# A change to a kernel

A Trainium2 kernel in Tile. Each change is traced through the code before it is run; then its result is given, and at the end why.

## The inputs

From the reference program:

~~~python
D_MODEL = 1024
BATCH = 1
SEQ = 256
DEPTH = 2
N_A_LAYERS = DEPTH // 2
N_B_LAYERS = DEPTH - N_A_LAYERS
EPS = 1e-6
NEG_INF = -1e30
ROPE_THETA = 10000.0
GLA_HEADS = 4
GLA_DK = D_MODEL // (2 * GLA_HEADS)
GLA_DV = D_MODEL // GLA_HEADS
GLA_GATE_RANK = 16
GLA_TAU = 16.0
GLA_CHUNK = 64
GLA_IN = 2 * GLA_HEADS * GLA_DK + 2 * GLA_HEADS * GLA_DV + GLA_GATE_RANK
NSA_HEADS = 16
NSA_KV_HEADS = 4
NSA_GROUP = NSA_HEADS // NSA_KV_HEADS
NSA_HEAD_DIM = D_MODEL // NSA_HEADS
CMP_BLOCK = 32
CMP_STRIDE = 16
CMP_HIDDEN = 4 * NSA_HEAD_DIM
SEL_BLOCK = 64
SEL_TOPK = 16
WINDOW = 512
NSA_QCHUNK = 32
NSA_IN = NSA_HEADS * NSA_HEAD_DIM + 3 * NSA_HEADS
NSA_KV_OUT = 6 * NSA_KV_HEADS * NSA_HEAD_DIM
FORCE_SCORE = 1e4
FFN_DIM = 2816
CONV_WIDTH = 3
gather_blocks = jax.vmap(jax.vmap(lambda blocks, ix: blocks[ix]))
DEPTH_2 = 1
CHUNK = 64
N_META = 16
D_MIX = D_MODEL
M_HEADS = 4
M_HEAD_DIM = (D_MIX // 2) // M_HEADS
M_WIDTH = M_HEADS * M_HEAD_DIM
CONV_W = 4
F_HEADS = 8
def setup_inputs(seed=0):
    out = dict(first_inputs(seed))
    for name, value in second_inputs(seed + 1).items():
        if name != "x":
            out[name + "_2"] = value
    return out
def setup_inputs(seed=0):
    import zlib
    import numpy as np
    out = dict(_drawn_inputs(seed))
    spreads = {}
    factors = {'gla_norm': 3.693,
     'kv_norm': 8.0,
     'cmp_pe_k': 8.0,
     'cmp_pe_v': 6.925,
     'norm_mix_2': 4.118,
     'b_igate_2': 64.0,
     'm_out_norm_2': 21.805,
     'f_q_norm_2': 8.0,
     'f_k_norm_2': 8.0,
     'norm_ffn_2': 22.996}
    for name, (base, spread) in spreads.items():
        noise = np.random.default_rng([zlib.crc32(name.encode()), seed]).standard_normal(out[name].shape)
        drawn = base * np.exp(spread * noise) if base else spread * noise
        out[name] = __import__('jax').numpy.asarray(drawn.astype(out[name].dtype))
    for name, factor in factors.items():
        out[name] = (out[name] * factor).astype(out[name].dtype)
    return out
~~~

## The kernel

This version passes the check below. Parts that the changes do not touch are left out, as marked.

~~~python
from contextlib import ExitStack
import concourse.bass as bass
import concourse.tile as tile
from concourse import mybir
F32 = mybir.dt.float32
F32R = mybir.dt.float32r
BF = mybir.dt.bfloat16
I32 = mybir.dt.int32
U32 = mybir.dt.uint32
AF = mybir.ActivationFunctionType
ALU = mybir.AluOpType
AX = mybir.AxisListType.X
PSUM = bass.MemoryType.PSUM
D = 1024
KT = 8
T = 256
NMETA = 16
L2 = T + NMETA
FF = 2816
NF = FF // 128
EPS = 1e-6
NEG = -1e30
class Pack:
    def __init__(self):
        self.parts, self.at, self.n = [], {}, 0
    def add(self, name, a):
        import numpy as np
        a = np.asarray(a, dtype=np.float32).reshape(128, -1)
        self.at[name] = (self.n, self.n + a.shape[1])
        self.n += a.shape[1]
        self.parts.append(a)
# ... lines 32 to 36 left out
MASKED = (16, 8, 4, 2, 1)
def prep(inp):
# ... lines 39 to 48 left out
        return np.ascontiguousarray(w.reshape(k // 256, 2, 128, f // 512, 512).transpose(3, 0, 2, 1, 4)).reshape(f // 512 * (k // 256), 128, 1024)
    A = {}
# ... lines 51 to 57 stand in the diff
        P0.add(f"conv{l}", cw.reshape(4, 2, NF, 128).transpose(3, 2, 1, 0))
    A["c0"] = P0.array()
    w = g["gla_w_in"][0]
    wa = np.concatenate([w[:, 3072:3088], z((D, 112), w.dtype)], axis=1)
# ... lines 62 to 64 left out
    A["gla_o"] = tunits(g["gla_w_o"][0])
    PG = Pack()
# ... lines 67 to 84 left out
    PN = Pack()
    half = 32
    inv = (np.float32(10000.0) ** (-np.arange(half, dtype=np.float32) / np.float32(half))).astype(np.float32)
    ang = np.arange(T, dtype=np.float32)[None, :] * inv[:, None]
    PN.add("cos", np.tile(np.cos(ang), (4, 1)))
    PN.add("sin", np.tile(np.sin(ang), (4, 1)))
# ... lines 91 to 120 left out
    PM = Pack()
# ... lines 122 to 139 left out
    A["p_v"] = g["peer_v_2"][0].reshape(128, 128, D)
    at = {"c0": P0.at, "cg": PG.at, "cn": PN.at, "cm": PM.at}
    A["x"] = g["x"].reshape(T, D)
    return A, at
# ... lines 144 to 149 stand in the diff
        self.k = 0
        self.bg = []
        self.ctiles = {}
        self.right = None
        self.wp = self.pool("w")
# ... lines 155 to 160 stand in the diff
        self.k += 1
        kw = {}
        if tag:
            kw["tag"] = tag
        if bufs:
            kw["bufs"] = bufs
        return pool.tile(shape, dt, name=f"{tag or 'v'}_{self.k}", **kw)
    def ps(self):
        self.k += 1
        return self.pp.tile([128, 512], F32, name=f"ps_{self.k}", tag="ps")
# ... lines 171 to 175 left out
    def cc(self, what, src="c0"):
        a, b = self.at[src][what]
        return self.ctiles[src][:, a:b]
    def tick(self, n=1):
        for _ in range(n):
            while self.bg:
                try:
                    next(self.bg[0])
                    break
                except StopIteration:
                    self.bg.pop(0)
    def drain(self):
        while self.bg:
            self.tick()
    def unit(self, ap):
        nc = self.nc
        raw = self.t(self.wp, [128, 1024], F32, tag="raw", bufs=self.RAW)
        nc.sync.dma_start(raw, ap)
        hi = self.t(self.wp, [128, 1024], F32R, tag="whi", bufs=self.SPL)
        nc.scalar.activation(hi, raw, AF.Copy)
        lo = self.t(self.wp, [128, 1024], F32R, tag="wlo", bufs=self.SPL)
        nc.vector.tensor_sub(lo, raw, hi.bitcast(F32))
        return hi, lo
    def split(self, hi, lo, src):
        self.nc.scalar.activation(hi, src, AF.Copy)
        self.nc.vector.tensor_sub(lo, src, hi.bitcast(F32))
    def mm3(self, o, lh, ll, rh, rl, first, last):
        nc = self.nc
        nc.tensor.matmul(o, lh, rh, start=first, stop=False)
        nc.tensor.matmul(o, lh, rl, start=False, stop=False)
        nc.tensor.matmul(o, ll, rh, start=False, stop=last)
    def unit_w(self, ap, xh, xl, n, o):
        hi, lo = self.unit(ap)
        for k in range(KT):
            s = slice(k * 128, (k + 1) * 128)
            self.mm3(o, hi[:, s], lo[:, s], xh[:, k, :n], xl[:, k, :n], k == 0, k == KT - 1)
    def gemm_w(self, units, xh, xl, n, evac, per=1):
        p = None
        for i in range(units.shape[0]):
            if i % per == 0:
                p = self.ps()
            self.unit_w(units[i], xh, xl, n, p[:, (i % per) * n:(i % per) * n + n])
            self.tick()
            if i % per == per - 1:
                evac(i // per, p)
    def gemm_t(self, units, xh, xl, tt, evac):
        for g in range(units.shape[0] // 4):
            ps = [self.ps() for _ in tt]
            for u in range(4):
                hi, lo = self.unit(units[4 * g + u])
                for j in range(2):
                    k = 2 * u + j
                    s = slice(512 * j, 512 * j + 512)
                    for o, (a, _) in zip(ps, tt):
                        a = slice(a, a + 128)
# ... lines 231 to 236 stand in the diff
        y = self.t(pool, [rows, n], tag=f"ny{n}", bufs=2)
        q = self.t(pool, [rows, n], tag=f"nq{n}", bufs=2)
        nc.vector.tensor_scalar(v, v, scale, EPS, op0=ALU.mult, op1=ALU.add)
        yi, vi = y.bitcast(I32), v.bitcast(I32)
        nc.vector.tensor_scalar(yi, vi, 1, None, op0=ALU.logical_shift_right)
        nc.vector.tensor_scalar(yi, yi, -1, 1597463007, op0=ALU.mult, op1=ALU.add)
        for _ in range(3):
            nc.vector.tensor_mul(q, y, y)
            nc.vector.scalar_tensor_tensor(q, q, -0.5, v, op0=ALU.mult, op1=ALU.mult)
            nc.vector.scalar_tensor_tensor(y, q, 1.5, y, op0=ALU.add, op1=ALU.mult)
        return y
    def open_right(self, gains, extra=()):
        self.right = ExitStack()
        self.rp = self.pool(f"right{self.k}", self.right, "right")
        self.gains = {}
        for g in gains:
            t = self.gains[g] = self.t(self.rp, [128, D])
            i = GAINS.index(g)
            self.nc.scalar.dma_start(t, self.A["gains"][i:i + 1].to_broadcast([128, D]))
    def close_right(self):
        self.right.close()
    def xt(self, pool=None, n=T, tag="xt"):
        return [self.t(pool or self.ap, [128, KT, n], F32R, tag=tag + c, bufs=1) for c in "hl"]
    def turn_half(self, xn, hi, lo, k, at):
        p = self.ps()
        for j in range(4):
            self.nc.tensor.transpose(p[:, j * 128:(j + 1) * 128], xn[:, j * 128:(j + 1) * 128], self.ident)
        src = p.rearrange("p (k t) -> p k t", k=4)
        self.split(hi[:, k:k + 4, at:at + 128], lo[:, k:k + 4, at:at + 128], src)
# ... lines 266 to 357 stand in the diff
        for t in range(2):
            for g in range(2):
# ... lines 360 to 366 stand in the diff
            for g in range(2):
                nrm.stat(t, g)
            nrm.start(t)
            for g in range(2):
                nrm.turn(t, g)
    def gla(self):
        nc = self.nc
        with ExitStack() as es:
# ... lines 375 to 380 left out
            xh, xl = self.xh, self.xl
# ... lines 382 to 390 left out
            levels = (128, 64, 32) + MASKED
            E = {}
            bf = b.rearrange("p h t -> p (h t)")
            kf = qk[:, 0].rearrange("p h t -> p (h t)")
            qf = qk[:, 1].rearrange("p h t -> p (h t)")
            def view(a, m):
                return a.rearrange("p (n u m) -> p n u m", u=2, m=m)
            def decays():
                z = self.t(sp, [128, 4, T])
                mn = self.t(sp, [128, 4, T])
                for h2 in range(2):
                    pz = self.ps()
                    for j in range(2):
# ... lines 404 to 407 left out
                        nc.vector.tensor_scalar(mn[:, h], zs, ba[:, h:h + 1], 0.0, op0=ALU.add, op1=ALU.min)
                nc.scalar.activation(z, z, AF.Exp, scale=-1.0)
                nc.scalar.activation(z, z, AF.Ln, bias=1.0)
                nc.vector.tensor_sub(z, mn, z)
# ... lines 412 to 426 stand in the diff
                    self.bg.append(decays())
                    return
                w, h = divmod(i - 1, 4)
                if w == 0:
                    nc.scalar.activation(qk[:, 0, h], p[:, :T], AF.Copy)
                else:
                    nc.scalar.activation(qk[:, 1, h], p[:, :T], AF.Copy, scale=128.0 ** -0.5)
# ... lines 434 to 436 left out
            self.drain()
# ... lines 438 to 440 left out
            oh, ol = self.xt(sp)
            ss = self.t(sp, [128, 8])
            def products(m):
# ... lines 444 to 464 left out
                else:
                    mask = self.cc(f"m{m}", "cg") if m else self.ident
                    for t in range(2):
                        p = self.ps()
                        for h in range(4):
                            s = slice(t * 128, t * 128 + 128)
                            nc.tensor.matmul(p[:, h * 128:(h + 1) * 128], kk[:, h, s], qq[:, h, s], start=True, stop=True)
                        nc.vector.copy_predicated(att[:, t * 4:t * 4 + 4], mask[:, None, :].bitcast(U32).to_broadcast([128, 4, 128]),
# ... lines 473 to 482 stand in the diff
                    prev = m
                    yield
# ... lines 485 to 487 left out
                for t in range(2):
                    for h2 in range(2):
                        p = po[t, h2] = self.ps()
                        for j in range(2):
# ... lines 492 to 494 left out
                                nc.tensor.matmul(o, attx[:, h], v[:, 0, h * 256:(h + 1) * 256], start=True, stop=False)
                            nc.tensor.matmul(o, att[:, t * 4 + h], v[:, t, h * 256:(h + 1) * 256], start=not t, stop=True)
# ... lines 497 to 503 stand in the diff
                        nc.vector.scalar_tensor_tensor(on[:, t, s], po[t, h // 2][:, (h % 2) * 256:(h % 2 + 1) * 256], r[:, t * 4 + h:t * 4 + h + 1],
                                                       gg[:, s], op0=ALU.mult, op1=ALU.mult)
                    yield
                for t in range(2):
                    nc.vector.tensor_mul(on[:, t, :512], on[:, t, :512], rg[:, t, :512])
                    self.turn_half(on[:, t, :512], oh, ol, 0, t * 128)
                    yield
            def evac_b(g, ps):
                for t in range(2):
                    s = slice((g % 2) * 512, (g % 2) * 512 + 512)
                    if g < 2:
                        nc.scalar.activation(v[:, t, s], ps[t], AF.Copy)
                    else:
                        nc.scalar.activation(rg[:, t, s], ps[t], AF.Silu)
            self.bg.append(attention())
            self.gemm_t(self.A["gla_b"], xh, xl, self.TT, evac_b)
            self.drain()
            for t in range(2):
# ... lines 522 to 529 stand in the diff
            gh = self.t(sp, [128, NF, T], F32R)
            gl = self.t(sp, [128, NF, T], F32R)
            cw = self.cc(f"conv{l}").rearrange("p (f u j) -> p f u j", u=2, j=4)
            def evac(i, p):
                if i == 0:
                    self.close_right()
                    nrm.append(after())
# ... lines 537 to 547 left out
            nrm = []
            self.gemm_w(self.A[f"up{l}"], self.xh, self.xl, T, evac, per=2)
            nrm = nrm[0]()
            ps = [[self.ps() for _ in range(2)] for _ in range(2)]
            def prod(f, t, g):
                hi, lo = un[f]
                s, w = slice(t * 128, t * 128 + 128), slice(512 * g, 512 * g + 512)
                self.mm3(ps[t][g], gh[:, f, s], gl[:, f, s], hi[:, w], lo[:, w], f == 0, f == NF - 1)
            un = {}
# ... lines 557 to 572 left out
            for f in last:
                prod(f, 1, 0)
            self.add_half(nrm, 1, 0, ps[1][0])
            nrm.turn(0, 0)
            prod(last[0], 1, 1)
            prod(last[1], 1, 1)
            nrm.turn(0, 1)
            prod(last[2], 1, 1)
# ... lines 581 to 588 stand in the diff
        return lambda: self.Norm(self, self.x, [("kv", self.kh, self.kl), ("mix1", self.xh, self.xl)])
    def nsa(self):
        nc = self.nc
        cn = lambda n: self.cc(n, "cn")
# ... lines 593 to 602 stand in the diff
            nc.gpsimd.tensor_copy(bid, self.ident)
            xh, xl, kh, kl = self.xh, self.xl, self.kh, self.kl
# ... lines 605 to 609 left out
            kT = self.t(sp, [128, 2, 2, T])
            qT = self.t(sp, [128, 8, T])
            qr = self.t(sp, [128, 8, T])
            vs = self.t(sp, [128, 2, 512])
            gt = self.t(sp, [128, 2, 48])
            pcT = self.t(sp, [128, 2, T])
            oh, ol = self.xt(sp)
            def rope(dst, raw):
                p = self.ps()
                nc.tensor.matmul(p, cn("rot"), raw.rearrange("p j t -> p (j t)"), start=True, stop=True)
                u = self.t(sp, [128, 2, T], tag="rp", bufs=1)
                nc.vector.tensor_mul(u, p.rearrange("p (j t) -> p j t", j=2), cn("sin")[:, None, :].to_broadcast([128, 2, T]))
                nc.gpsimd.tensor_mul(dst, raw, cn("cos")[:, None, :].to_broadcast([128, 2, T]))
                nc.vector.tensor_add(dst, dst, u)
            def rope_later(*a):
                yield
                rope(*a)
                yield
            def compress(n, raw):
                xx = [self.t(sp, [128, 520], tag=f"cx{i}", bufs=1) for i in range(2)]
                nc.gpsimd.memset(xx[1][:, 512:], 0.0)
                for e in range(2):
                    p = self.ps()
                    nc.tensor.matmul(p, cn(f"dup{e}"), raw.rearrange("p j t -> p (j t)"), start=True, stop=True)
                    src = p.rearrange("p (j b s u) -> p j b s u", j=2, b=16, u=2)
                    for par in range(2):
                        r = slice(64 * par, 64 * par + 64)
                        for i in range(2):
                            nc.vector.tensor_add(xx[i][:, :512].rearrange("p (j e b s) -> p j e b s", j=2, e=2, s=8)[r, :, e],
                                                 src[r, :, :, :, par],
                                                 cn(f"pe{n}")[r, 8 * i:8 * i + 8][:, None, None, :].to_broadcast([64, 2, 16, 8]))
                yield
# ... lines 642 to 650 stand in the diff
                yield
                p = self.ps()
                for u in range(2):
                    nc.tensor.transpose(p[:, u * 64:u * 64 + 64], ge[:, u * 128:(u + 1) * 128], self.ident[:64, :64])
                gT = self.t(sp, [128, 2, 64], tag="geT", bufs=2)
                nc.vector.tensor_copy(gT.rearrange("p u n -> p (u n)"), p[:, :128])
                yield
                p = self.ps()
                if n == "k":
                    for u in range(2):
                        nc.tensor.matmul(p[:, :64], cn("w2k")[:, u * 128:(u + 1) * 128], gT[:, u], start=u == 0, stop=u == 1)
                    for par in range(2):
                        r = slice(64 * par, 64 * par + 64)
# ... lines 664 to 674 left out
                for j in range(2):
                    nc.vector.tensor_mul(vblk[:, 4 * j:4 * j + 4],
# ... lines 677 to 693 stand in the diff
                a = slice(t * 128, t * 128 + 128)
                for k in range(KT):
                    s = slice(k * 128, k * 128 + 48)
                    self.mm3(p[:, t * 48:(t + 1) * 48], xh[:, k, a], xl[:, k, a], hi[:, s], lo[:, s], k == 0, k == KT - 1)
            gf = gt.rearrange("p t c -> p (t c)")
# ... lines 699 to 705 stand in the diff
                for i in range(2):
                    for g in range(2):
                        f = 2 * i + g
                        nc.tensor.matmul(pc[i][32 * f:32 * f + 32, :T], kc[:, j].rearrange("p u n -> p (u n)"), qT[:, 4 * j + f],
                                         start=True, stop=True, tile_position=(0, 32 * f))
                    a = slice(64 * i, 64 * i + 64)
                    nc.scalar.activation(ct[a], pc[i][a, :T], AF.Copy)
# ... lines 713 to 800 left out
            def heads(a, b):
                for h in range(a, b):
                    scores(h)
                    yield
                    if h >= 2:
                        values(h - 2)
                    if h >= 1:
                        turned(h - 1)
                    yield
                if b == 16:
                    values(14)
                    turned(15)
# ... lines 813 to 831 stand in the diff
        meta = self.t(self.rp, [NMETA, D])
        nc.scalar.dma_start(meta, self.A["meta"])
        def make():
            ss = self.t(self.rp, [NMETA, 1])
            sq = self.t(self.rp, [NMETA, D])
            nc.scalar.activation(sq, meta, AF.Square, accum_out=ss)
            r = self.rstd(self.rp, ss, 1, 1.0 / D)
# ... lines 839 to 845 left out
    def mix2(self):
        nc = self.nc
        cm = lambda n: self.cc(n, "cm")
        with ExitStack() as es:
            sp = self.pool("mix2", es)
            self.consts("cm", sp)
            bcm = self.t(sp, [128, 128], BF)
            bid = self.t(sp, [128, 128], BF)
            nc.gpsimd.tensor_copy(bcm, cm("causal"))
            nc.gpsimd.tensor_copy(bid, self.ident)
            sel = self.t(sp, [128, 12], F32R)
            nc.vector.tensor_copy(sel, cm("sel"))
# ... lines 858 to 864 stand in the diff
            gT = self.t(sp, [128, 3, 128])
            ones = self.t(sp, [128, L2])
            nc.gpsimd.memset(ones, 1.0)
            fkT = self.t(sp, [128, 4, L2])
            fqT = self.t(sp, [128, 4, T])
            fv = self.t(sp, [128, 3, 512])
            mT = self.t(sp, [128, 8, L2])
# ... lines 872 to 874 left out
            yh, yl = self.xt(sp)
            E = [self.t(sp, [128, 4, T]) for _ in range(3)]
# ... lines 877 to 931 left out
            def evac_w(i, p):
                if i == 0:
                    self.bg.append(gates(p))
                    return
                i -= 1
                w = cq[:, i]
                o = self.t(sp, [128, L2], tag="cv", bufs=2)
                s = p[:, :L2]
                nc.scalar.activation(o, s, AF.Copy, scale=w[:, 3:4])
                for j in (2, 1, 0):
                    d = 3 - j
                    nc.vector.scalar_tensor_tensor(o[:, d:], s[:, :L2 - d], w[:, j:j + 1], o[:, d:], op0=ALU.mult, op1=ALU.add)
                nc.scalar.activation(mT[:, i], o, AF.Silu)
# ... lines 945 to 1025 left out
            def foxes():
                for h in range(10):
                    if h < 8:
                        fox(h)
                    if 2 <= h:
                        fox_v(h - 2)
                    if 1 <= h < 9:
                        fox_t(h - 1)
                    yield
            def mlstm():
                dn = self.t(sp, [128, 8])
                ss = self.t(sp, [128, 8])
                e = self.t(sp, [128, 8])
                po = []
                for t in range(2):
                    for h in range(4):
# ... lines 1042 to 1050 left out
                        sq = self.t(sp, [128, 128], tag="msq", bufs=2)
# ... lines 1052 to 1055 left out
                nc.vector.tensor_add(e.rearrange("p (t h) -> p t h", t=2), gT[:, 1:, 32:36], gT[:, 1:, 96:100])
                nc.scalar.activation(e, e, AF.Exp, scale=-1.0)
                nc.vector.scalar_tensor_tensor(dn, dn, -1.0, dn, op0=ALU.mult, op1=ALU.max)
                nc.vector.tensor_max(dn, dn, e)
# ... lines 1060 to 1066 stand in the diff
                        s = so[:, t, h * 128:(h + 1) * 128]
                        nc.vector.scalar_tensor_tensor(s, po[t * 2 + h // 2][:, (h % 2) * 129:(h % 2) * 129 + 128],
                                                       r[:, t * 4 + h:t * 4 + h + 1], s, op0=ALU.mult, op1=ALU.mult)
# ... lines 1070 to 1079 left out
            def evac_fv(g, ps):
                for i in range(3):
                    nc.scalar.activation(fv[:, i], ps[i], AF.Copy)
            def evac_mv(g, ps):
                for i in range(3):
                    nc.scalar.activation(mv[:, i, :, :128], ps[i].rearrange("p (h d) -> p h d", h=4), AF.Copy)
            def evac_mo(g, ps):
                for i in range(2):
# ... lines 1088 to 1107 stand in the diff
        x, xh, xl = self.x, self.xh, self.xl
        with ExitStack() as es:
            hp = self.pool("peerh", es)
            sp = self.pool("peer", es)
            i128 = self.t(sp, [128, 128, NB], BF)
            nc.gpsimd.iota(i128, pattern=[[1, 128], [0, NB]], base=0, channel_multiplier=0, allow_small_or_imprecise_dtypes=True)
            iT = self.t(sp, [128, T], BF)
# ... lines 1115 to 1133 left out
            def v_load(c, bufs=2):
                un = self.unit(self.A["p_v"][c])
# ... lines 1136 to 1142 left out
            def v_chunk(c):
                un, w = v_load(c)
# ... lines 1145 to 1170 left out
            with ExitStack() as es2:
# ... lines 1172 to 1208 left out
                def finish():
# ... lines 1210 to 1255 left out
                    rest = self.t(kp, [128, T], tag="ex", bufs=1)
# ... lines 1257 to 1262 left out
                qT = {}
# ... lines 1264 to 1280 left out
                self.drain()
            hb = self.pool("peerh2", es)
            op = self.pool("onehot", es)
            def phase(fs, half=None):
                n = len(fs)
# ... lines 1286 to 1292 stand in the diff
            phase(U(32, 48), 0)
            phase(V(0, 32))
            H.pop(0)
# ... lines 1296 to 1307 left out
def tile_network(tc, A, at, out):
    with ExitStack() as es:
# ... lines 1310 to 1318 stand in the diff
    import numpy as np
    import concourse.bacc as bacc
    from concourse.bass_utils import run_bass_kernel_spmd
    arrays, at = prep(inputs)
    nc = bacc.Bacc("TRN2", target_bir_lowering=False, num_devices=1)
    arrays = {"in_" + k: np.ascontiguousarray(v) for k, v in arrays.items()}
    A = {k[3:]: nc.dram_tensor(k, v.shape, mybir.dt.from_np(v.dtype), kind="ExternalInput").ap() for k, v in arrays.items()}
# ... lines 1326 to 1330 left out
~~~

## The check

Each version is built for the chip and then run in the instruction-level simulator with its race detector on. The run must end, and the outputs must be finite and agree with the reference within bounds. A version can fail by a data race, a semaphore race, a deadlock, NaN or inf, wrong values, a read of memory that it has not written, or a refusal by the build. The simulator fills memory that was never written with NaN and refuses most reads of bytes that still belong to an earlier tile. Tile gives a tile its slot at its first write; tiles of one tag take their slots in the order in which the code first writes them, while other ready work may be reordered; a deadlock over slots is found when the kernel is built. The race detector takes semaphore waits and drains, with what follows from them, as order. Queue order serves between TensorE's matmuls and transposes, except in the row-tile case below; on another engine it does not order a compute instruction's write after an earlier compute instruction's read, whatever the distance. It also counts as data races, when nothing orders them, two engines on one PSUM bank and 32-partition quadrant, reads included; two matmuls from different row tiles of one tiling mode into one bank and quadrant; and two Pool instructions in which different Q7 cores both read or both write the same 16 partitions, the cores being counted from each operand's start partition. A wait on an engine's compute instruction covers its earlier compute instructions. Most reads of SBUF or PSUM bytes last written under another tensor's name are refused, padding included.

## Change 1, to the kernel above

~~~diff
--- before.py
+++ after.py
@@ -51,7 +51,6 @@
     p = np.arange(128)[:, None]
     c = np.arange(128)[None, :]
     P0 = Pack()
-    P0.add("ident", (p == c))
     P0.add("b_alpha", cols(g["gla_b_alpha"][0]))
     for l in range(2):
         cw = np.stack([g["ffn_conv_w"][l][j] for j in range(3)] + [g["ffn_conv_b"][l]])
@@ -144,6 +143,7 @@
 class Net:
     RAW, SPL = 4, 4
     TT = ((0, 128), (128, 128))
+    TM = ((0, NMETA), (NMETA, 128), (NMETA + 128, 128))
     def __init__(self, tc, A, at, stack):
         self.tc, self.nc, self.A, self.at = tc, tc.nc, A, at
         self.es = stack
@@ -155,6 +155,12 @@
         self.cp = self.pool("c")
         self.ap = self.pool("act")
         self.pp = stack.enter_context(tc.tile_pool(name="ps", bufs=8, space=PSUM))
+        self.ident = self.t(self.cp, [128, 128])
+        self.neg = self.t(self.cp, [128, 8])
+        self.nc.gpsimd.memset(self.ident, 0.0)
+        self.nc.gpsimd.affine_select(self.ident, self.ident, pattern=[[-1, 128]], compare_op=ALU.not_equal, fill=1.0, base=0,
+                                     channel_multiplier=1)
+        self.nc.gpsimd.memset(self.neg, -0.5)
     def pool(self, name, stack=None, side=None):
         return (stack or self.es).enter_context(self.tc.tile_pool(name=name, bufs=1, side=side, reuse_waits="tile"))
     def t(self, pool, shape, dt=F32, tag=None, bufs=None):
@@ -231,6 +237,11 @@
                         self.mm3(o, xh[:, k, a], xl[:, k, a], hi[:, s], lo[:, s], k == 0, k == KT - 1)
                 self.tick()
             evac(g, ps)
+    def root(self, pool, v, n, scale):
+        r = self.t(pool, [128, n])
+        self.nc.gpsimd.tensor_scalar(r, v, scale, EPS, op0=ALU.mult, op1=ALU.add)
+        self.nc.gpsimd.tensor_tensor(r, r, self.neg[:, :n], op=ALU.pow)
+        return r
     def rstd(self, pool, v, n, scale):
         nc = self.nc
         rows = v.shape[0]
@@ -266,92 +277,130 @@
     class Norm:
         def __init__(self, net, x, dests, at=0):
             self.n, self.x, self.dests, self.at = net, x, dests, at
+            self.src = x
             self.ss = net.t(net.rp, [128, 4])
             self.xn = {}
         def half(self, t, g):
             return self.x[:, t, g * 512:(g + 1) * 512]
-        def square(self, ss, t, g):
+        def square(self, ss, t, g, x):
             sq = self.n.t(self.n.rp, [128, 512], BF, tag="sq", bufs=2)
-            self.n.nc.scalar.activation(sq, self.half(t, g), AF.Square, accum_out=ss[:, 2 * t + g:2 * t + g + 1])
+            self.n.nc.vector.scalar_tensor_tensor(sq, x, 1.0 / D, x, op0=ALU.mult, op1=ALU.mult, accum_out=ss[:, 2 * t + g:2 * t + g + 1])
         def stat(self, t, g):
-            self.square(self.ss, t, g)
-        def rms(self, ss, t):
+            self.square(self.ss, t, g, self.half(t, g))
+        def pow(self, v):
+            r = self.n.t(self.n.rp, [128, 1], tag="nr", bufs=4)
+            self.n.nc.gpsimd.tensor_tensor(r, v, self.n.neg[:, 0:1], op=ALU.pow)
+            return r
+        def root(self, t):
             v = self.n.t(self.n.rp, [128, 1], tag="nv", bufs=4)
-            self.n.nc.vector.tensor_add(v, ss[:, 2 * t:2 * t + 1], ss[:, 2 * t + 1:2 * t + 2])
-            return v
-        def root(self, t):
-            return self.n.rstd(self.n.rp, self.rms(self.ss, t), 1, 1.0 / D)
+            self.n.nc.gpsimd.tensor_scalar(v, self.ss[:, 2 * t:2 * t + 1], self.ss[:, 2 * t + 1:2 * t + 2], EPS, op0=ALU.add, op1=ALU.add)
+            return self.pow(v)
+        def scale(self, t, i):
+            for g in range(2):
+                c = slice(g * 512, (g + 1) * 512)
+                xn = self.xn[t, g, i] = self.n.t(self.n.rp, [128, 512], tag="xn", bufs=4)
+                self.n.nc.vector.scalar_tensor_tensor(xn, self.src[:, t, c], self.rs[t], self.n.gains[self.dests[i][0]][:, c],
+                                                      op0=ALU.mult, op1=ALU.mult)
+        rs = {}
         def start(self, t):
-            r = self.root(t)
-            for g in range(2):
-                for i, (gain, _, _) in enumerate(self.dests):
-                    xn = self.xn[t, g, i] = self.n.t(self.n.rp, [128, 512], tag="xn", bufs=4)
-                    self.n.nc.vector.scalar_tensor_tensor(xn, self.half(t, g), r, self.n.gains[gain][:, g * 512:(g + 1) * 512],
-                                                          op0=ALU.mult, op1=ALU.mult)
-        def turn(self, t, g):
-            for i, (_, hi, lo) in enumerate(self.dests):
-                self.n.turn_half(self.xn[t, g, i], hi, lo, 4 * g, self.at + t * 128)
+            self.rs = {**self.rs, t: self.root(t)}
+            self.scale(t, 0)
+        def turn(self, t, g, i=0):
+            _, hi, lo = self.dests[i]
+            self.n.turn_half(self.xn[t, g, i], hi, lo, 4 * g, self.at + t * 128)
+        def second(self):
+            for t in range(2):
+                self.scale(t, 1)
+                yield
+                for g in range(2):
+                    self.turn(t, g, 1)
+                    yield
     class Norm2(Norm):
         def __init__(self, net, x, dests, at):
             super().__init__(net, x, dests, at)
             self.s2 = net.t(net.rp, [128, 4])
+            self.src = net.t(net.rp, [128, 2, D])
+        def square(self, ss, t, g, x):
+            sq = self.n.t(self.n.rp, [128, 512], BF, tag="sq", bufs=2)
+            self.n.nc.scalar.activation(sq, x, AF.Square, scale=1.0 / 32.0, accum_out=ss[:, 2 * t + g:2 * t + g + 1])
         def stat(self, t, g):
-            self.square(self.ss, t, g)
-            h = self.half(t, g)
-            self.n.nc.vector.tensor_mul(h, h, self.n.gains["fin"][:, g * 512:(g + 1) * 512])
-            self.square(self.s2, t, g)
+            c = slice(g * 512, (g + 1) * 512)
+            self.n.nc.vector.tensor_mul(self.src[:, t, c], self.half(t, g), self.n.gains["fin"][:, c])
+            self.square(self.ss, t, g, self.half(t, g))
+            self.square(self.s2, t, g, self.src[:, t, c])
         def root(self, t):
             nc = self.n.nc
-            r = super().root(t)
-            v = self.rms(self.s2, t)
-            nc.vector.tensor_mul(v, v, r)
-            nc.vector.tensor_mul(v, v, r)
-            r2 = self.n.rstd(self.n.rp, v, 1, 1.0 / D)
-            nc.vector.tensor_mul(r2, r2, r)
-            self.r = r
+            r = self.r = super().root(t)
+            v = self.n.t(self.n.rp, [128, 1], tag="nv", bufs=4)
+            nc.gpsimd.tensor_scalar(v, self.s2[:, 2 * t:2 * t + 1], self.s2[:, 2 * t + 1:2 * t + 2], r, op0=ALU.add, op1=ALU.mult)
+            nc.gpsimd.tensor_scalar(v, v, r, EPS, op0=ALU.mult, op1=ALU.add)
+            r2 = self.pow(v)
+            nc.gpsimd.tensor_mul(r2, r2, r)
             return r2
         def start(self, t):
             super().start(t)
-            self.n.nc.scalar.activation(self.x[:, t], self.x[:, t], AF.Copy, scale=self.r)
+            self.n.nc.scalar.activation(self.x[:, t], self.src[:, t], AF.Copy, scale=self.r)
     def add_half(self, nrm, t, g, p):
         h = nrm.half(t, g)
         self.nc.vector.tensor_add(h, p, h)
         nrm.stat(t, g)
-    def residual(self, units, xh, xl, nrm):
-        ps = [self.ps() for _ in range(2)]
-        for u in range(4):
-            hi, lo = self.unit(units[u])
-            for j in range(2):
-                k, s = 2 * u + j, slice(512 * j, 512 * j + 512)
-                for t in range(2):
-                    a = slice(t * 128, t * 128 + 128)
-                    self.mm3(ps[t], xh[:, k, a], xl[:, k, a], hi[:, s], lo[:, s], k == 0, k == KT - 1)
-            self.tick()
-        for t in range(2):
-            self.add_half(nrm, t, 0, ps[t])
-        ps = [self.ps() for _ in range(2)]
-        un = []
-        def prod(t, u):
-            hi, lo = un[u]
+    class Residual:
+        def __init__(self, net, units, xh, xl):
+            self.n, self.units, self.xh, self.xl = net, units, xh, xl
+            self.ps = None
+            self.done = 0
+        def prod(self, ps, t, u, un):
+            hi, lo = un
             for j in range(2):
                 k, s = 2 * u + j, slice(512 * j, 512 * j + 512)
                 a = slice(t * 128, t * 128 + 128)
-                self.mm3(ps[t], xh[:, k, a], xl[:, k, a], hi[:, s], lo[:, s], k == 0, k == KT - 1)
-        for u in range(4):
-            un.append(self.unit(units[4 + u]))
-            prod(0, u)
-        self.add_half(nrm, 0, 1, ps[0])
-        nrm.start(0)
-        prod(1, 0)
-        prod(1, 1)
-        nrm.turn(0, 0)
-        prod(1, 2)
-        nrm.turn(0, 1)
-        prod(1, 3)
-        self.add_half(nrm, 1, 1, ps[1])
-        nrm.start(1)
-        nrm.turn(1, 0)
-        nrm.turn(1, 1)
+                self.n.mm3(ps[t], self.xh[:, k, a], self.xl[:, k, a], hi[:, s], lo[:, s], k == 0, k == KT - 1)
+        def step(self):
+            if not self.ps:
+                self.ps = [self.n.ps() for _ in range(2)]
+            un = self.n.unit(self.units[self.done])
+            for t in range(2):
+                self.prod(self.ps, t, self.done, un)
+            self.done += 1
+        def finish(self, nrm, fill=None):
+            n = self.n
+            while self.done < 4:
+                self.step()
+                n.tick()
+            for t in range(2):
+                n.add_half(nrm, t, 0, self.ps[t])
+            ps = [n.ps() for _ in range(2)]
+            un = []
+            for u in range(4):
+                un.append(n.unit(self.units[4 + u]))
+                self.prod(ps, 0, u, un[u])
+            n.add_half(nrm, 0, 1, ps[0])
+            nrm.start(0)
+            self.prod(ps, 1, 0, un[0])
+            self.prod(ps, 1, 1, un[1])
+            nrm.turn(0, 0)
+            self.prod(ps, 1, 2, un[2])
+            nrm.turn(0, 1)
+            self.prod(ps, 1, 3, un[3])
+            n.add_half(nrm, 1, 1, ps[1])
+            nrm.start(1)
+            nrm.turn(1, 0)
+            nrm.turn(1, 1)
+    def lead(self, units, xh, xl, tt):
+        un = [self.unit(units[u]) for u in range(4)]
+        ps = [self.ps() for _ in tt]
+        def prod(i):
+            a = slice(tt[i][0], tt[i][0] + 128)
+            for u in range(4):
+                for j in range(2):
+                    k, s = 2 * u + j, slice(512 * j, 512 * j + 512)
+                    self.mm3(ps[i], xh[:, k, a], xl[:, k, a], un[u][0][:, s], un[u][1][:, s], k == 0, k == KT - 1)
+        for i in range(len(tt) - 1):
+            prod(i)
+        def rest():
+            prod(len(tt) - 1)
+            return ps
+        return rest
     def begin(self):
         nc = self.nc
         x = self.x = self.t(self.ap, [128, 2, D])
@@ -360,7 +409,6 @@
                 nc.sync.dma_start(x[:, t, g * 512:(g + 1) * 512], self.A["x"][t * 128:(t + 1) * 128, g * 512:(g + 1) * 512])
         self.open_right(["mix0"])
         self.consts("c0", self.cp)
-        self.ident = self.cc("ident")
         self.xh, self.xl = self.xt(n=L2)
         nrm = self.Norm(self, x, [("mix0", self.xh, self.xl)])
         for t in range(2):
@@ -412,15 +460,17 @@
                 for h in range(4):
                     nc.vector.tensor_tensor_scan(b[:, h], ones, z[:, h], 0.0, op0=ALU.mult, op1=ALU.add)
                 yield
-                for m in levels:
-                    n = 512 // m
-                    e = E[m] = self.t(sp, [128, 1024])
-                    ev, bv = view(e, m), view(bf, m)
-                    r = bv[:, :, 0, m - 1:m].to_broadcast([128, n, m])
-                    nc.vector.tensor_sub(ev[:, :, 0], r, bv[:, :, 0])
-                    nc.vector.tensor_sub(ev[:, :, 1], bv[:, :, 1], r)
-                    nc.scalar.activation(e, e, AF.Exp, scale=1.0 / 16.0)
-                    yield
+                for m in levels[:4]:
+                    decay(m)
+                    yield
+            def decay(m):
+                n = 512 // m
+                e = E[m] = self.t(sp, [128, 1024])
+                ev, bv = view(e, m), view(bf, m)
+                r = bv[:, :, 0, m - 1:m].to_broadcast([128, n, m])
+                nc.vector.tensor_sub(ev[:, :, 0], r, bv[:, :, 0])
+                nc.vector.tensor_sub(ev[:, :, 1], bv[:, :, 1], r)
+                nc.scalar.activation(e, e, AF.Exp, scale=1.0 / 16.0)
             def evac_a(i, p):
                 if i == 0:
                     nc.vector.tensor_copy(aT, p[:16, :T])
@@ -473,10 +523,12 @@
                                                   p.rearrange("p (h t) -> p h t", h=4))
             def attention():
                 prev = None
-                for m in levels + (0,):
+                for i, m in enumerate(levels + (0,)):
+                    if i + 4 < len(levels):
+                        decay(levels[i + 4])
                     if m:
                         ev = view(E[m], m)
-                        nc.vector.tensor_mul(ev[:, :, 0], ev[:, :, 0], view(kf, m)[:, :, 0])
+                        nc.gpsimd.tensor_mul(ev[:, :, 0], ev[:, :, 0], view(kf, m)[:, :, 0])
                         nc.gpsimd.tensor_mul(ev[:, :, 1], ev[:, :, 1], view(qf, m)[:, :, 1])
                     if prev is not None:
                         products(prev)
@@ -497,7 +549,7 @@
                             sq = self.t(sp, [128, 256], tag="sq", bufs=2)
                             nc.scalar.activation(sq, o, AF.Square, accum_out=ss[:, t * 4 + h:t * 4 + h + 1])
                     yield
-                r = self.rstd(sp, ss, 8, 1.0 / 256)
+                r = self.root(sp, ss, 8, 1.0 / 256)
                 for t in range(2):
                     for h in range(4):
                         s = slice(h * 256, (h + 1) * 256)
@@ -522,8 +574,8 @@
                 nc.vector.tensor_mul(on[:, t, 512:], on[:, t, 512:], rg[:, t, 512:])
                 self.turn_half(on[:, t, 512:], oh, ol, 4, t * 128)
             nrm = self.Norm(self, self.x, [("ffn0", self.xh, self.xl)])
-            self.residual(self.A["gla_o"], oh, ol, nrm)
-    def ffn(self, l, after):
+            self.Residual(self, self.A["gla_o"], oh, ol).finish(nrm)
+    def ffn(self, l, after, lead):
         nc = self.nc
         with ExitStack() as es:
             sp = self.pool(f"ffn{l}", es)
@@ -581,8 +633,10 @@
             prod(last[3], 1, 1)
             self.add_half(nrm, 1, 1, ps[1][1])
             nrm.start(1)
+            self.rest = lead()
             nrm.turn(1, 0)
             nrm.turn(1, 1)
+            self.nrm = nrm
     def before_nsa(self):
         self.open_right(["kv", "mix1"])
         self.kh, self.kl = self.xt(self.rp, tag="kt")
@@ -593,10 +647,13 @@
         with ExitStack() as es:
             sp = self.pool("nsa", es)
             self.consts("cn", sp)
-            w1 = {}
-            for n in "kv":
-                w1[n] = self.t(sp, [128, 16, 256], tag="w1", bufs=1)
-                nc.scalar.dma_start(w1[n], self.A[f"cw1{n}"])
+            w1 = []
+            def load_w1(n, i):
+                w = self.t(sp, [128, 4, 256], tag="w1", bufs=4)
+                nc.sync.dma_start(w, self.A[f"cw1{n}"][:, 4 * i:4 * i + 4])
+                w1.append(w)
+            for i in range(4):
+                load_w1("k", i)
             bcm = self.t(sp, [128, 128], BF)
             bid = self.t(sp, [128, 128], BF)
             nc.gpsimd.tensor_copy(bcm, cn("causal"))
@@ -642,9 +699,12 @@
                 ph = self.ps()
                 for jj in range(16):
                     i = jj // 8
-                    nc.tensor.matmul(ph[:64, :256], xx[i].rearrange("p (n s) -> p n s", s=8)[:, i:i + 64, jj % 8], w1[n][:, jj],
+                    nc.tensor.matmul(ph[:64, :256], xx[i].rearrange("p (n s) -> p n s", s=8)[:, i:i + 64, jj % 8], w1[0][:, jj % 4],
                                      start=jj == 0, stop=jj == 15)
-                    if jj == 7:
+                    if jj % 4 == 3:
+                        w1.pop(0)
+                        if n == "k":
+                            load_w1("v", jj // 4)
                         yield
                 ge = self.t(sp, [64, 256], tag="ge", bufs=2)
                 nc.scalar.activation(ge, ph[:64, :256], AF.Gelu_apprx_tanh)
@@ -677,17 +737,21 @@
                                          p[:, j * 128:(j + 1) * 128].rearrange("p (u d) -> p u d", u=2)[:, None].to_broadcast([128, 4, 2, 64]),
                                          cn("blk").rearrange("p (g u) -> p g u", u=2)[:, :, :, None].to_broadcast([128, 4, 2, 64]))
                 yield
+            later = []
             def evac_kv(i, p):
                 raw = self.t(sp, [128, 2, T], tag="kraw", bufs=2)
                 nc.scalar.activation(raw.rearrange("p j t -> p (j t)"), p, AF.Copy)
-                self.bg.append(compress("kv"[i], raw) if i < 2 else rope_later(kT[:, i - 2], raw))
+                if i < 2:
+                    self.bg.append(compress("kv"[i], raw))
+                else:
+                    self.bg.insert(0, rope_later(kT[:, i - 2], raw))
+            ps = self.rest()
+            for t in range(2):
+                nc.scalar.activation(vs[:, t], ps[t], AF.Copy)
+            self.bg.append(self.nrm.second())
             self.gemm_w(self.A["kv_a"], kh, kl, T, evac_kv, per=2)
-            def evac_v(g, ps):
-                for t in range(2):
-                    nc.scalar.activation(vs[:, t], ps[t], AF.Copy)
-            self.gemm_t(self.A["kv_b"], kh, kl, self.TT, evac_v)
-            self.close_right()
-            self.open_right(["ffn1"])
+            while self.bg and len(self.bg) > 2:
+                self.tick()
             hi, lo = self.unit(self.A["nsa_q"][0])
             p = self.ps()
             for t in range(2):
@@ -699,7 +763,6 @@
             nc.scalar.activation(gf, p[:, :96], AF.Exp, scale=-1.0)
             nc.vector.tensor_scalar(gf, gf, 1.0, None, op0=ALU.add)
             nc.vector.reciprocal(gf, gf)
-            self.tick()
             def comp(j):
                 pc = [self.ps() for _ in range(2)]
                 ct = self.t(sp, [128, T], tag="ct", bufs=1)
@@ -813,19 +876,63 @@
                     yield
                     values(15)
                     yield
-            def evac_q(i, p):
-                q = qT[:, 2 * i:2 * i + 2]
-                nc.scalar.activation(q.rearrange("p j t -> p (j t)"), p, AF.Copy, scale=0.125)
-                self.bg.append(rope_later(qr[:, 2 * i:2 * i + 2], q))
-                if i == 1:
-                    self.bg.append(comp(0))
-                    self.bg.append(heads(0, 8))
-            self.gemm_w(self.A["nsa_q"][1:], xh, xl, T, evac_q, per=2)
-            self.bg.insert(1, comp(1))
-            self.bg.append(heads(8, 16))
+            qu = self.A["nsa_q"][1:]
+            qp = {}
+            def query(f):
+                i, j = divmod(f, 2)
+                if j == 0:
+                    qp[i] = self.ps()
+                self.unit_w(qu[f], xh, xl, T, qp[i][:, j * T:(j + 1) * T])
+                if j:
+                    q = qT[:, 2 * i:2 * i + 2]
+                    nc.scalar.activation(q.rearrange("p j t -> p (j t)"), qp.pop(i), AF.Copy, scale=0.125)
+            def ropes(i):
+                rope(qr[:, 2 * i:2 * i + 2], qT[:, 2 * i:2 * i + 2])
+            for f in range(4):
+                query(f)
+                self.tick()
+                if f == 2:
+                    ropes(0)
+            res = self.Residual(self, self.A["nsa_o"], oh, ol)
             self.drain()
+            self.close_right()
+            self.open_right(["ffn1"])
+            hg = heads(0, 16)
+            c0, c1 = comp(0), comp(1)
+            step = lambda g: next(g, None)
+            query(4)
+            ropes(1)
+            step(c0)
+            step(hg)
+            query(5)
+            step(c0)
+            step(hg)
+            step(hg)
+            query(6)
+            ropes(2)
+            step(c0)
+            step(hg)
+            query(7)
+            step(c0)
+            step(c1)
+            step(hg)
+            step(hg)
+            ropes(3)
+            step(c1)
+            for i in range(3):
+                step(hg)
+                step(hg)
+                if i < 2:
+                    step(c1)
+            for f in range(4):
+                for i in range(4 if f < 3 else 9):
+                    step(hg)
+                    if i == 1 and f >= 1:
+                        res.step()
+            for _ in hg:
+                pass
             nrm = self.Norm(self, self.x, [("ffn1", self.xh, self.xl)])
-            self.residual(self.A["nsa_o"], oh, ol, nrm)
+            res.finish(nrm)
     def before_mix2(self):
         nc = self.nc
         self.open_right(["fin", "mix2"])
@@ -858,7 +965,7 @@
             gqk = self.t(sp, [128, 1])
             nc.vector.scalar_tensor_tensor(gqk, cm("g_q"), 0.125, cm("g_k"), op0=ALU.mult, op1=ALU.mult)
             xh, xl = self.xh, self.xl
-            TM = ((0, NMETA), (NMETA, 128), (NMETA + 128, 128))
+            TM = self.TM
             G = self.t(sp, [128, L2])
             Gh = self.t(sp, [128, L2], F32R)
             Gl = self.t(sp, [128, L2], F32R)
@@ -1060,7 +1167,7 @@
                 nc.vector.reciprocal(dn, dn)
                 nc.vector.tensor_mul(ss, ss, dn)
                 nc.vector.tensor_mul(ss, ss, dn)
-                r = self.rstd(sp, ss, 8, 1.0 / 128)
+                r = self.root(sp, ss, 8, 1.0 / 128)
                 nc.vector.tensor_mul(r, r, dn)
                 for t in range(2):
                     for h in range(4):
@@ -1088,20 +1195,28 @@
                     nc.scalar.activation(so[:, i], ps[i], AF.Exp, scale=-1.0)
                     nc.vector.tensor_scalar(so[:, i], so[:, i], 1.0, None, op0=ALU.add)
                     nc.vector.reciprocal(so[:, i], so[:, i])
-            self.gemm_w(self.A["m_w"], xh, xl, L2, evac_w)
-            self.bg.append(weights())
-            self.gemm_t(self.A["m_t"][0:4], xh, xl, TM, lambda g, ps: self.bg.insert(0, head_norm(ps, TM, fkT, None)))
-            self.gemm_t(self.A["m_t"][4:8], xh, xl, TM[1:], lambda g, ps: self.bg.insert(0, head_norm(ps, TM[1:], fqT, gqk)))
+            bg = self.bg
+            bg.append(head_norm(self.rest(), TM, fkT, None))
+            self.gemm_w(self.A["m_w"][0:1], xh, xl, L2, evac_w)
+            self.gemm_t(self.A["m_t"][4:8], xh, xl, TM[1:], lambda g, ps: bg.append(head_norm(ps, TM[1:], fqT, gqk)))
+            self.gemm_w(self.A["m_w"][1:], xh, xl, L2, lambda i, p: evac_w(i + 1, p))
+            self.gemm_t(self.A["m_t"][16:20], xh, xl, TM[1:], evac_mo)
+            bg.append(weights())
+            self.gemm_t(self.A["m_t"][12:16], xh, xl, TM, evac_mv)
+            self.drain()
+            bg.append(mlstm())
             self.gemm_t(self.A["m_t"][8:12], xh, xl, TM, evac_fv)
-            self.bg.append(foxes())
-            self.gemm_t(self.A["m_t"][12:16], xh, xl, TM, evac_mv)
-            self.gemm_t(self.A["m_t"][16:20], xh, xl, TM[1:], evac_mo)
             self.close_right()
             self.open_right(["ffn2"])
-            self.bg.append(mlstm())
+            res = self.Residual(self, self.A["m_o"], yh, yl)
+            fx = foxes()
+            for i, _ in enumerate(fx):
+                self.tick()
+                if i in (2, 5, 7, 9):
+                    res.step()
             self.drain()
             nrm = self.Norm(self, self.x, [("ffn2", self.xh, self.xl)])
-            self.residual(self.A["m_o"], yh, yl, nrm)
+            res.finish(nrm)
     def peer(self, out):
         nc = self.nc
         NB = 16
@@ -1286,7 +1401,7 @@
                 bb = list(range(T // NB)) if half is not None else []
                 for i, f in enumerate(fs):
                     f()
-                    while bb and len(bb) > (T // NB) * (n - 1 - i) / n:
+                    while bb and len(bb) > (T // NB) * (n - 3 - i) / (n - 2):
                         gates_batch(half, bb.pop(0), op)
             U = lambda a, b: [lambda c=c: u_pair(c) for c in range(a, b)]
             V = lambda a, b: [lambda c=c: v_chunk(c) for c in range(a, b)]
@@ -1310,9 +1425,9 @@
         n = Net(tc, A, at, es)
         n.begin()
         n.gla()
-        n.ffn(0, n.before_nsa)
+        n.ffn(0, n.before_nsa, lambda: n.lead(A["kv_b"], n.kh, n.kl, n.TT))
         n.nsa()
-        n.ffn(1, n.before_mix2)
+        n.ffn(1, n.before_mix2, lambda: n.lead(A["m_t"], n.xh, n.xl, n.TM))
         n.mix2()
         n.peer(out)
 def kernel(**inputs):
~~~

### Trace

1. The diff, hunk by hunk.
- `ident` leaves the `c0` pack; it and `neg` become tiles of pool `c`, made on Pool. `TM` moves to the class.
- New `root` uses a Pool `pow`. `Norm` uses Pool for its root, and its second destination goes to a generator `second`. `Norm2` keeps `src` apart from `x`.
- `residual` becomes `Residual` (`step`, `finish`). New `lead` holds four units and two or three PSUM tiles across phases.
- `gla`: the last four decays are made inside `attention`, and one multiply moves to Pool.
- `ffn`: `lead()` is called before the last two turns.
- `nsa`: `w1` comes in quarter tiles (tag `w1`, bufs 4). `rope_later` is inserted at the head of `bg`, `second` is put in `bg` before `kv_a`, and the query and head loop is hand-ordered.
- `mix2`: GEMMs are reordered and residual steps interleaved. `peer`: gate batches end two items earlier.

2. Constants. `ident` is memset to 0, then `affine_select` with `channel_multiplier=1` and `[[-1, 128]]` evaluates p - c; where it is nonzero the 0 stays, else 1.0. Both Pool writes cover the same partitions, and Tile adds the wait for the in-place read. `neg` is [128, 8]; uses take `[:, :n]` with n = 8 and `0:1`. All are written before any reader.

3. Norm arithmetic. `x * (1/D) * x` accumulates the mean square of a half; `ss0 + ss1 + EPS`, then power -0.5, is the inverse root. `Norm2` squares with scale 1/32, and 1/32² = 1/1024, the same. Its second root forms (s0+s1)·r, then ·r + EPS, then `pow`, then ·r. All Pool operands are SBUF tiles, so the GpSimd ban on PSUM is not touched. `x` is rewritten from `src` only in `start`, after both `stat` calls for that t.

4. `lead`. Are its inputs written? For `TT`, `prod(0)` reads columns 0:128 of `kh`, filled by `turn(0,0)` and `turn(0,1)`; `prod(1)` is put off to `rest`, after `turn(1,*)`. For `TM`, slices are 0:128 and 16:144, covered by meta and t = 0, and 144:272 waits for `rest`. The four units fill all `SPL = 4` slots, but no `unit` call is printed between `lead` and `self.rest()`. That one closes.

5. `nsa`, background order. Before `kv_a`, the printed code leaves `bg` with only `second`, which yields three times per t (after `scale` and after each `turn`), six in all. `kv_a` gives evacuations 0..3 with `per=2`, so eight units, and `gemm_w` ticks after each unit before `evac`.
- Units 0, 1: second yields 1, 2; evac 0 writes raw0 and appends compress k.
- Units 2, 3: yields 3, 4; evac 1 writes raw1 and appends compress v.
- Units 4, 5: yields 5, 6; evac 2 writes raw2 and inserts rope0 at index 0.
- Units 6, 7: rope0's bare yield, then its body; evac 3 writes raw3 and inserts rope1 at index 0.
- Then `while self.bg and len(self.bg) > 2`: rope1's yield, rope1's body, then one tick pops rope1, rope0 and second and starts compress k.
So `second` is complete before `nsa_q[0]` reads `xh`; that part holds.

6. The same order against the slots: `raw = self.t(sp, [128, 2, T], tag="kraw", bufs=2)`. Can raw2 get a slot? raw0's reader is compress k's `nc.tensor.matmul(p, cn(f"dup{e}"), raw...)`, raw1's the same in compress v; neither has been issued by evac 2. raw2's first write, the activation in `evac_kv`, must therefore wait for a matmul that the code writes later. By itself that is not fatal, since other ready work may be moved ahead.

7. Can compress k's `dup` matmul be moved ahead? It writes `p = self.ps()`, tag `ps`. In the code, rope0's `p = self.ps()` and its matmul on raw2 come at unit 7, before compress k's. Tiles of one tag are first written in code order. Hence:
- rope0's `ps` tile waits for raw2;
- raw2 waits for the slot of raw0;
- raw0 is released only after compress k's `dup` matmuls;
- those first-write `ps` tiles that follow rope0's.
The cycle is closed. Free PSUM banks do not help, because the order within the tag stops it, not the count of eight.

8. Was it also present before? There compress k and v were appended before the ropes, so no rope's PSUM tile preceded the `dup` tiles. The `insert(0, ...)`, together with `second` taking the first six ticks, makes the difference.

9. Remaining places, briefly. `w1`: compress k pops quarter i and then loads v's quarter i into a slot whose last reader is already written; four slots suffice. `res.step` for u = 0, 1, 2 comes after 18, 22 and 26 head steps, where `turned` has reached heads 7, 9 and 11; u = 2 reads k = 4, 5, heads 8 to 11 at 64 wide, just done. `comp(1)` starts after `query(7)`.

10. `mix2`: `res.step` at i = 2 reads `yh` k = 0, 1, whose writers (lines 1070 to 1079) are left out; no finding rests on it. `phase`: at i = n - 3 the bound is 0, so all batches are issued.

11. Weighing. The slot cycle between `kraw` and `ps` follows from fixed trip counts and holds on every schedule that keeps tag order, so it should be met when the kernel is built, before any value is computed. No data race or wrong value was found among the printed lines that would come first. The forecast is a deadlock over slots in `nsa`; the doubt left is how strictly tag order binds.

Verdict before the run: it deadlocks (chance of passing: 10 in 100).

### Result

The version deadlocked.

~~~text
DeadlockException: Deadlock detected!
Tile cx1_623_3947 (needed by I-3948, InstMemset from kernel.py::687) is waiting for a slot of tag 'cx1' of pool 'nsa' (bufs=1); all of that tag's slots are held by cx1_590_3707.
Tile w1_602_3815 (needed by I-3816, InstDMACopy from kernel.py::653) is waiting for a slot of tag 'w1' of pool 'nsa' (bufs=4); all of that tag's slots are held by w1_528_3355, w1_529_3357, w1_530_3359, w1_531_3361.
Tile kraw_576_3629 (needed by I-3630, InstActivation from kernel.py::743) is waiting for a slot of tag 'kraw' of pool 'nsa' (bufs=2); all of that tag's slots are held by kraw_555_3478, kraw_566_3552.
Tile whi_615_3899 (needed by I-3900, InstActivation from kernel.py::201) is waiting for a slot of tag 'whi' of pool 'w' (bufs=4); all of that tag's slots are held by whi_594_3723, whi_599_3782, whi_604_3819, whi_609_3857.
Tile raw_670_4198 (needed by I-4199, InstDMACopy from kernel.py::199) is waiting for a slot of tag 'raw' of pool 'w' (bufs=4); all of that tag's slots are held by raw_614_3897, raw_634_4006, raw_648_4077, raw_661_4144.
If the tiles on a line above must be live at the same time, raise bufs= for their tag or give some of them another tag.
  line 1442, in kernel: with tile.TileContext(nc) as tc:
~~~

## Trying a fix

Steps 6 and 7 found it: `kraw_576` is raw2, and `kraw_555` and `kraw_566` are raw0 and raw1, awaiting `compress`. The `w1_602` and `cx1_623` lines follow. Rope inputs need storage outside `kraw`; idle `qT` columns supply it and keep the new order.

~~~diff
--- before.py
+++ after.py
@@ -740,5 +740,5 @@
             later = []
             def evac_kv(i, p):
-                raw = self.t(sp, [128, 2, T], tag="kraw", bufs=2)
+                raw = self.t(sp, [128, 2, T], tag="kraw", bufs=2) if i < 2 else qT[:, 2 * i:2 * i + 2]
                 nc.scalar.activation(raw.rearrange("p j t -> p (j t)"), p, AF.Copy)
                 if i < 2:
~~~

Only raw0 and raw1 now use the two `kraw` slots. Rope inputs sit in `qT[:, 4:6]` and `qT[:, 6:8]`, read before `drain` ends and rewritten by ScalarE after queries 5 and 7, a dependency Tile tracks. No SBUF is added. The remaining risk is a second fault hidden by this deadlock: PSUM slots in the `heads` or `foxes` loops with `res.step`, or left-out readers in `mix2`. That risk is moderate. Chance of passing: 77 in 100.

The patched version read memory that it had not written, or went out of bounds.

~~~text
RuntimeError: Attempt to read data for sbuf tensor xth_543_3378 (id: 462) accessed memory that's potentially conflicting with
  - v_79_491 (line 173, 
~~~

### A second try, on top of the first

The slot deadlock is gone, and an unwritten read that it hid shows. The cut message names `xth_543`, by tile counting `oh` of `nsa`; `v_79` left the old bytes. `nsa_o` is read through `res.step`. Twelve head steps precede the last loop, so `i == 1` puts the three residual steps after 18, 22 and 26. Iteration h ends at step 2h+2 and issues `values(h - 2)`: after 26 only `values(10)` has run. The third step reads k = 4, 5, heads 8 to 11 at least, so head 11 is missing. Step 9 counted `turned` instead; output likely comes from `values`. A repair must delay that read. Step 33 follows `values(14)`, which also covers likely pairing of heads four apart; the first two move to 20 and 24.

~~~diff
--- before.py
+++ after.py
@@ -928,5 +928,5 @@
                 for i in range(4 if f < 3 else 9):
                     step(hg)
-                    if i == 1 and f >= 1:
+                    if f >= 1 and i == (3 if f < 3 else 8):
                         res.step()
             for _ in hg:
~~~

The residual steps now follow `values(7)`, `values(9)` and `values(14)`, so columns 0 to 5 of `oh` should be written when read. The two residual PSUM tiles are taken later, which does not lengthen their hold. Doubt remains over the left-out writers: a turn of eight heads at once would still be too late, and `mix2` may have a similar early read of `yh` at i = 2 behind this one. Chance of passing: 70 in 100.

The patched version passed the check.

The run confirms that the two patches together cure both faults for the check; the patched version was not run on a chip. The number of `xth_543`, between `w1_531` and `kraw_555`, fits the tile `oh`, but the cut message does not name the reading instruction, and the writers of `oh` are in left-out lines. Which heads fill k = 4, 5 is not printed either, so "heads 8 to 11 at least" and "head 11 is missing" in the second try are unproven. No run tested the moves to steps 20 and 24 alone, so their need is unproven, as is waiting until 33 rather than 28. The third residual step now has only the last head step, `values(15)`, behind it. No further place shows a need to mend.

## Why change 1 failed

For the deadlock, the deciding rule is given with the check: tiles of one tag are first written in the order in which the code writes them. A tile waiting for a slot must therefore not feed a first write that stands, within its tag, ahead of one on which the slot's release depends. Before the change, both compressions stood ahead of both ropes in `bg`, which protected the two slots.

For the read that followed, the rule is also given with the check: most reads of bytes last written under another tensor's name are refused. Tile orders a read after the writes that the code places before it; it cannot supply a write that the code places later. Before the change, `self.drain()` finished all heads before `self.residual(self.A["nsa_o"], oh, ol, nrm)`, so every column of `oh` was written first. The hand-ordered loop took that protection away, and the count of head steps has to replace it.

On a chip. The build stops while the instructions are being ordered, so no program exists and nothing reaches a chip.

The trace in hindsight. The forecast was right for the fault that stopped the build. Step 7 decided it; steps 5 and 6 supply the order, and their eight units, six yields and four evacuations recount correctly. The message does not itself name the `ps` link, but it lists no `ps` slot shortage either.

Step 3 is false at "accumulates the mean square of a half": 512 squares times 1/1024 give half of that half's mean square; the later sum is right.

Step 9 missed the second fault. Its counts 18, 22 and 26 recount correctly, but it is false at "just done": it counts `turned`, where `values` lags one head more. The bodies of both are left out; that `values` writes the output is inferred. The run after the first patch was refused, and the patched version, with the residual steps later, passed. Its `w1` claim stands. Step 10 left `yh` open, and the patched version passed with those lines unchanged.

To carry over. When background generators are reordered, list for each tag the first writes in the new code order, and check that no tile waiting for a slot feeds a first write that stands, within its tag, ahead of one on which the release of that slot depends. Where a drain before a reader is replaced by counted steps, count to the stage that writes the reader's bytes, not to an earlier stage of the pipeline.
